# Attention phase: zero-padded low-order query operand, softmax denominators spread by PE transpose instead of a DRAM round trip, shorter output combine

A Trainium2 kernel in Tile, reviewed for correctness before it was run.

## The reference

~~~python
import jax, jax.numpy as jnp
from jax import lax
import numpy as np
D_MODEL = 1024
BATCH = 1
SEQ = 4096
DEPTH = 1
CHUNK = 64
N_LEFT_CHUNKS = 8
BAND = (N_LEFT_CHUNKS + 1) * CHUNK
MIX_WIDTH = D_MODEL
ATTN_WIDTH = MIX_WIDTH // 2
HEAD_DIM = 64
N_HEADS = ATTN_WIDTH // HEAD_DIM
REL_CLIP = 256
POOL_WIDTH = MIX_WIDTH - ATTN_WIDTH
POOL_WINDOWS = (2, 4, 8, 16)
N_POOL_GROUPS = len(POOL_WINDOWS)
POOL_GROUP = POOL_WIDTH // N_POOL_GROUPS
IN_WIDTH = 3 * ATTN_WIDTH + POOL_WIDTH + MIX_WIDTH
EPS = 1e-6
NEG_INF = -1e30
kernel_name = "hybrid_chunk_attn_pool_block"
def rms_norm(x, g):
    xf = x.astype(jnp.float32)
    y = xf * lax.rsqrt(jnp.mean(xf * xf, axis=-1, keepdims=True) + EPS)
    return (y * g.astype(jnp.float32)).astype(x.dtype)
def chunk_attention(q, k, v, rel_bias):
    B, S, H, Dh = q.shape
    n_chunks = S // CHUNK
    pad = N_LEFT_CHUNKS * CHUNK
    kp = jnp.pad(k, ((0, 0), (pad, 0), (0, 0), (0, 0)))
    vp = jnp.pad(v, ((0, 0), (pad, 0), (0, 0), (0, 0)))
    a = jnp.arange(CHUNK)[:, None]
    j = jnp.arange(BAND)[None, :]
    rel = j - pad - a
    idx = jnp.clip(rel, -REL_CLIP, REL_CLIP) + REL_CLIP
    bias = rel_bias.astype(jnp.float32)[:, idx]
    scale = HEAD_DIM ** -0.5
    band_offsets = jnp.arange(BAND) - pad
    def one_chunk(n):
        start = n * CHUNK
        qn = lax.dynamic_slice_in_dim(q, start, CHUNK, axis=1)
        kn = lax.dynamic_slice_in_dim(kp, start, BAND, axis=1)
        vn = lax.dynamic_slice_in_dim(vp, start, BAND, axis=1)
        s = jnp.einsum('bqhd,bkhd->bhqk', qn, kn).astype(jnp.float32) * scale + bias[None]
        valid = (start + band_offsets) >= 0
        s = jnp.where(valid[None, None, None, :], s, NEG_INF)
        p = jax.nn.softmax(s, axis=-1).astype(vn.dtype)
        return jnp.einsum('bhqk,bkhd->bqhd', p, vn)
    out = lax.map(one_chunk, jnp.arange(n_chunks))
    return jnp.transpose(out, (1, 0, 2, 3, 4)).reshape(B, S, H * Dh)
def multiscale_pool(u, w_pool, pool_scale):
    B, S, _ = u.shape
    uf = u.astype(jnp.float32).reshape(B, S, N_POOL_GROUPS, POOL_GROUP)
    cs = jnp.concatenate([jnp.zeros((B, 1, N_POOL_GROUPS, POOL_GROUP), jnp.float32),
                          jnp.cumsum(uf, axis=1)], axis=1)
    t = jnp.arange(S)[:, None]
    win = jnp.array(POOL_WINDOWS, dtype=jnp.int32)[None, :]
    lo = jnp.maximum(t + 1 - win, 0)
    cnt = jnp.minimum(t + 1, win).astype(jnp.float32)
    g_idx = jnp.arange(N_POOL_GROUPS)[None, :]
    window_sum = cs[:, 1:] - cs[:, lo, g_idx]
    mixed = window_sum / cnt[None, :, :, None] - uf
    y = jnp.einsum('bsgi,gio->bsgo', mixed.astype(u.dtype), w_pool)
    return y.reshape(B, S, POOL_WIDTH) * pool_scale
def setup_inputs(seed: int = 0) -> dict:
    key = jax.random.key(seed)
    ks = jax.random.split(key, 12)
    f32 = jnp.float32
    x = jax.random.normal(ks[0], (BATCH, SEQ, D_MODEL), f32)
    c = jax.random.normal(ks[1], (BATCH, D_MODEL), f32)
    norm_g = 1.0 + 0.02 * jax.random.normal(ks[2], (DEPTH, D_MODEL), f32)
    w_ada = 0.5 * D_MODEL ** -0.5 * jax.random.normal(ks[3], (DEPTH, D_MODEL, 3 * D_MODEL), f32)
    b_ada = 0.02 * jax.random.normal(ks[4], (DEPTH, 3 * D_MODEL), f32)
    w_in = D_MODEL ** -0.5 * jax.random.normal(ks[5], (DEPTH, D_MODEL, IN_WIDTH), f32)
    q_norm_g = 1.0 + 0.02 * jax.random.normal(ks[6], (DEPTH, HEAD_DIM), f32)
    k_norm_g = 1.0 + 0.02 * jax.random.normal(ks[7], (DEPTH, HEAD_DIM), f32)
    rel_bias = 0.5 * jax.random.normal(ks[8], (DEPTH, N_HEADS, 2 * REL_CLIP + 1), f32)
    w_pool = POOL_GROUP ** -0.5 * jax.random.normal(ks[9], (DEPTH, N_POOL_GROUPS, POOL_GROUP, POOL_GROUP), f32)
    pool_scale = 1.0 + 0.02 * jax.random.normal(ks[10], (DEPTH, POOL_WIDTH), f32)
    w_out = MIX_WIDTH ** -0.5 * jax.random.normal(ks[11], (DEPTH, MIX_WIDTH, D_MODEL), f32)
    return {"x": x, "c": c, "norm_g": norm_g, "w_ada": w_ada, "b_ada": b_ada,
            "w_in": w_in, "q_norm_g": q_norm_g, "k_norm_g": k_norm_g,
            "rel_bias": rel_bias, "w_pool": w_pool, "pool_scale": pool_scale,
            "w_out": w_out}
def reference(x, c, norm_g, w_ada, b_ada, w_in, q_norm_g, k_norm_g, rel_bias,
              w_pool, pool_scale, w_out):
    B, S, _ = x.shape
    for l in range(DEPTH):
        mod = c @ w_ada[l] + b_ada[l]
        shift, scale, gate = jnp.split(mod, 3, axis=-1)
        h = rms_norm(x, norm_g[l]) * (1.0 + scale[:, None, :]) + shift[:, None, :]
        proj = h @ w_in[l]
        o1 = ATTN_WIDTH
        o2 = 2 * ATTN_WIDTH
        o3 = 3 * ATTN_WIDTH
        o4 = o3 + POOL_WIDTH
        q = rms_norm(proj[..., :o1].reshape(B, S, N_HEADS, HEAD_DIM), q_norm_g[l])
        k = rms_norm(proj[..., o1:o2].reshape(B, S, N_HEADS, HEAD_DIM), k_norm_g[l])
        v = proj[..., o2:o3].reshape(B, S, N_HEADS, HEAD_DIM)
        u = proj[..., o3:o4]
        z = proj[..., o4:]
        a_out = chunk_attention(q, k, v, rel_bias[l])
        p_out = multiscale_pool(u, w_pool[l], pool_scale[l])
        y = jnp.concatenate([a_out, p_out], axis=-1) * jax.nn.silu(z)
        x = x + gate[:, None, :] * (y @ w_out[l])
    return x
_drawn_inputs = setup_inputs
def setup_inputs(seed=0):
    import zlib
    import numpy as np
    out = dict(_drawn_inputs(seed))
    spreads = {}
    factors = {'norm_g': 7.117,
     'b_ada': 3.612,
     'q_norm_g': 8.0,
     'k_norm_g': 8.0,
     'rel_bias': 6.399,
     'pool_scale': 8.0}
    for name, (base, spread) in spreads.items():
        noise = np.random.default_rng([zlib.crc32(name.encode()), seed]).standard_normal(out[name].shape)
        drawn = base * np.exp(spread * noise) if base else spread * noise
        out[name] = __import__('jax').numpy.asarray(drawn.astype(out[name].dtype))
    for name, factor in factors.items():
        out[name] = (out[name] * factor).astype(out[name].dtype)
    return out
~~~

## The kernel before

This version passed the check below.

~~~python
from contextlib import ExitStack
import numpy as np
import concourse.bass as bass
import concourse.tile as tile
from concourse import mybir
from concourse._compat import with_exitstack
from concourse.masks import make_identity
F32 = mybir.dt.float32
F32R = mybir.dt.float32r
BF16 = mybir.dt.bfloat16
I32 = mybir.dt.int32
AF = mybir.ActivationFunctionType
ALU = mybir.AluOpType
AX = mybir.AxisListType
PSUM = bass.MemoryType.PSUM
DRAM = bass.MemoryType.DRAM
P = 128
D = 1024
S = 4096
KT = D // P
SG = 512
NSG = S // SG
NB = SG // P
H = 8
HD = 64
HP = 4
WIN = 640
LOOK = 1
RLB = 2
EPS = 1e-6
NEG = 1e30
C_C, C_NG, C_BA, C_PS, C_GQ, C_GK, C_END = 0, 8, 16, 40, 44, 45, 46
def merge(*lists):
    items = []
    for n, l in enumerate(lists):
        for i, f in enumerate(l):
            items.append(((i + 0.5) / len(l), n, i, f))
    items.sort(key=lambda t: t[:3])
    for t in items:
        t[3]()
@with_exitstack
def block_kernel(ctx, tc, x, xT, par, crow, w_adaT, w_in, w_uT, bias, w_pool, w_out, rcnt, out):
    nc = tc.nc
    ctx.enter_context(nc.allow_non_contiguous_dma(reason="small columns"))
    const = ctx.enter_context(tc.tile_pool(name="const", bufs=1))
    dram = ctx.enter_context(tc.tile_pool(name="dram", bufs=1, space=DRAM))
    w1 = ctx.enter_context(tc.tile_pool(name="w1", bufs=12))
    sh = ctx.enter_context(tc.tile_pool(name="b_h", bufs=3))
    pp = ctx.enter_context(tc.tile_pool(name="pp", bufs=2, space=PSUM))
    hT_d = [dram.tile([NB, P, KT, P], F32, name=f"hT_d{i}") for i in range(NSG)]
    gz_d = [dram.tile([4, P, SG], F32, name=f"gz_d{i}") for i in range(NSG)]
    yT_d = [dram.tile([NB, P, KT, P], F32, name=f"yT_d{i}") for i in range(NSG)]
    rs_d = [dram.tile([1, SG], F32, name=f"rs_d{i}") for i in range(NSG)]
    rl_d = [dram.tile([1, SG], F32, name=f"rl_d{i}") for i in range(4)]
    gate_d = dram.tile([1, D], F32, name="gate_d")
    ident = const.tile([P, P], F32, name="ident")
    make_identity(nc, ident)
    pt = const.tile([P, C_END], F32, name="pt")
    nc.sync.dma_start(pt, par)
    wi = w_in.rearrange("(k p) n -> p k n", p=P)
    xTv = xT.rearrange("(k p) t -> p k t", p=P)
    wo = w_out.rearrange("(k p) n -> p k n", p=P)
    def rsqrt(pool, src, n, inv_n, tag, eng=None):
        v = pool.tile([P, n], F32, name=f"{tag}v", tag=f"{tag}v", bufs=2)
        y = pool.tile([P, n], F32, name=f"{tag}y", tag=f"{tag}y", bufs=2)
        w = pool.tile([P, n], F32, name=f"{tag}w", tag=f"{tag}w", bufs=2)
        nc.vector.tensor_scalar(v, src, inv_n, EPS, op0=ALU.mult, op1=ALU.add)
        nc.vector.tensor_scalar(w.bitcast(I32), v.bitcast(I32), 1, None, op0=ALU.logical_shift_right)
        nc.vector.tensor_scalar(y.bitcast(I32), w.bitcast(I32), -1, 0x5F3759DF, op0=ALU.mult, op1=ALU.add)
        for _ in range(3):
            if eng is not None:
                eng.tensor_tensor(w, y, y, op=ALU.mult)
                eng.tensor_tensor(w, w, v, op=ALU.mult)
                eng.tensor_scalar(w, w, -0.5, 1.5, op0=ALU.mult, op1=ALU.add)
                eng.tensor_tensor(y, w, y, op=ALU.mult)
                continue
            nc.vector.scalar_tensor_tensor(w, y, -0.5, y, op0=ALU.mult, op1=ALU.mult)
            nc.vector.tensor_tensor(w, w, v, op=ALU.mult)
            nc.vector.scalar_tensor_tensor(y, w, 1.5, y, op0=ALU.add, op1=ALU.mult)
        return y
    def split(hi, lo, raw, eng):
        nc.scalar.copy(hi, raw)
        eng.tensor_tensor(lo, raw, hi.bitcast(F32), op=ALU.subtract)
    hq = {}
    NBLK = S // P
    def load_h(src, key, b, half, eng=None):
        sg, i = divmod(b, NB)
        raw = sh.tile([P, 4, P], F32, name="bhr", bufs=2)
        nc.sync.dma_start(raw, src[sg][i, :, half * 4 : half * 4 + 4, :])
        a_ = sh.tile([P, 4, P], F32R, name="bhh")
        l_ = sh.tile([P, 4, P], F32R, name="bhl")
        split(a_, l_, raw, eng or nc.gpsimd)
        for k in range(4):
            hq[key, half * 4 + k] = (a_[:, k, :], l_[:, k, :])
    WB = {}
    def load_wqkv(ph, part, stage, eng):
        q0 = ph * 256
        if part == 0:
            for j in range(KT // 2):
                a_ = w1.tile([P, 2, 512], F32R, name="w")
                b_ = w1.tile([P, 2, 512], F32R, name="w")
                for t in range(2):
                    s_ = stage()
                    r0 = (2 * j + t) * P
                    nc.sync.dma_start(
                        s_.rearrange("p (a n) -> p a n", a=2),
                        w_in[r0 : r0 + P, 0:1024].rearrange("p (a n) -> p a n", a=2)[:, :, q0 : q0 + 256],
                    )
                    split(a_[:, t, :], b_[:, t, :], s_, eng)
                    WB[ph, 0, 2 * j + t] = (a_[:, t, :], b_[:, t, :])
        else:
            for j in range(KT // 4):
                a_ = w1.tile([P, 4, 256], F32R, name="w")
                b_ = w1.tile([P, 4, 256], F32R, name="w")
                for t in range(2):
                    s_ = stage()
                    sv = s_.rearrange("p (a n) -> p a n", a=2)
                    k = 4 * j + 2 * t
                    nc.sync.dma_start(sv, wi[:, k : k + 2, 1024 + q0 : 1280 + q0])
                    split(a_[:, 2 * t : 2 * t + 2, :], b_[:, 2 * t : 2 * t + 2, :], sv, eng)
                    for q in range(2):
                        WB[ph, 1, k + q] = (a_[:, 2 * t + q, :], b_[:, 2 * t + q, :])
    with ExitStack() as ca:
        w2 = ca.enter_context(tc.tile_pool(name="a_w", bufs=12))
        wc = ca.enter_context(tc.tile_pool(name="a_c", bufs=1))
        xp = ca.enter_context(tc.tile_pool(name="a_x", bufs=4))
        hp = ca.enter_context(tc.tile_pool(name="a_h", bufs=9))
        st = ca.enter_context(tc.tile_pool(name="a_st", bufs=2))
        pp2 = ca.enter_context(tc.tile_pool(name="a_pp", bufs=4, space=PSUM))
        ptp = ca.enter_context(tc.tile_pool(name="a_pt", bufs=2, space=PSUM))
        xn, rbs = {}, {}
        def load_x(sg):
            ssq = st.tile([P, NB], F32, name="ssq")
            xs = []
            for b in range(NB):
                xt = xp.tile([P, D], F32, name="xt")
                t0 = sg * SG + b * P
                nc.sync.dma_start(xt, x[t0 : t0 + P, :])
                if sg == 0:
                    junk = xp.tile([P, D], BF16, name="rb", tag="rb", bufs=1)
                else:
                    junk = sh.tile([P, D], BF16, name="bhh", tag="bhh")
                nc.scalar.activation(junk, xt, AF.Square, accum_out=ssq[:, b : b + 1])
                xs.append(xt)
            r = rsqrt(st, ssq, NB, 1.0 / D, "rx")
            if sg == 0:
                for b in range(NB):
                    if b % 2:
                        nc.scalar.activation(xs[b], xs[b], AF.Copy, scale=r[:, b : b + 1])
                    else:
                        nc.vector.tensor_scalar(xs[b], xs[b], r[:, b : b + 1], None, op0=ALU.mult)
                xn[sg] = xs
                return
            nc.sync.dma_start(rs_d[sg].rearrange("o (b p) -> p (o b)", p=P), r)
            rb = xp.tile([P, SG], F32, name="rb", bufs=1)
            nc.sync.dma_start(rb, rs_d[sg].broadcast_to([P, SG]))
            rbs[sg] = rb
        mod = const.tile([P, 24], F32, name="mod")
        gcol = const.tile([P, KT], F32, name="gcol")
        psc = pt[:, C_PS : C_PS + 4]
        cb = wc.tile([P, D], F32, name="cb")
        def ada(pool, n):
            s_ = pool.tile([P, D], F32, name="xt" if pool is xp else "w_s")
            nc.sync.dma_start(s_, w_adaT[n * P : (n + 1) * P, :])
            acc = st.tile([P, 1], F32, name="acc", bufs=4)
            nc.vector.tensor_tensor_reduce(
                out=s_, in0=s_, in1=cb, scale=1.0, scalar=0.0, op0=ALU.mult, op1=ALU.add, accum_out=acc
            )
            nc.vector.tensor_tensor(mod[:, n : n + 1], acc, pt[:, C_BA + n : C_BA + n + 1], op=ALU.add)
        turn = [0]
        def a_stage():
            turn[0] += 1
            t = ("bhh", "bhl")[turn[0] % 2]
            return sh.tile([P, 512], F32, name=t, tag=t)
        G0 = [2560, 1536, 2048]
        WA = {}
        uv = w_uT.rearrange("(g i) k -> i g k", i=P)
        wph = wc.tile([P, 4, P], F32R, name="wph")
        wpl = wc.tile([P, 4, P], F32R, name="wpl")
        def load_wpool():
            s_ = a_stage().rearrange("p (g o) -> p g o", g=4)
            nc.sync.dma_start(s_, w_pool.rearrange("g i o -> i g o"))
            split(wph, wpl, s_, nc.gpsimd)
        WH = {}
        def fold_wu(k):
            j, t = divmod(k, 2)
            if t == 0:
                pool = w1 if j < 2 else w2
                WH[j] = (pool.tile([P, 2, 512], F32R, name="w"), pool.tile([P, 2, 512], F32R, name="w"))
            s_ = a_stage().rearrange("p (g k) -> p g k", g=4)
            nc.sync.dma_start(s_, uv[:, :, k * P : (k + 1) * P])
            a_ = wc.tile([P, 4, P], F32R, name="wuh", bufs=2)
            b_ = wc.tile([P, 4, P], F32R, name="wul", bufs=2)
            split(a_, b_, s_, nc.gpsimd)
            ps = ptp.tile([P, SG], F32, name="xtp")
            for g in range(4):
                o = ps[:, g * P : (g + 1) * P]
                nc.tensor.matmul(o, a_[:, g, :], wph[:, g, :], start=True, stop=False)
                nc.tensor.matmul(o, a_[:, g, :], wpl[:, g, :], start=False, stop=False)
                nc.tensor.matmul(o, b_[:, g, :], wph[:, g, :], start=False, stop=True)
            hi, lo = WH[j][0][:, t, :], WH[j][1][:, t, :]
            split(hi, lo, ps, nc.vector)
            WA[1, k] = (hi, lo)
        def load_wa(g, j):
            pool = w1 if (g == 0 or (g == 1 and j < 2)) else w2
            a_ = pool.tile([P, 2, 512], F32R, name="w")
            b_ = pool.tile([P, 2, 512], F32R, name="w")
            for t in range(2):
                s_ = a_stage()
                nc.sync.dma_start(s_, wi[:, 2 * j + t, G0[g] : G0[g] + 512])
                split(a_[:, t, :], b_[:, t, :], s_, nc.gpsimd if g == 0 else nc.vector)
                WA[g, 2 * j + t] = (a_[:, t, :], b_[:, t, :])
        order = [("zp", g) for g in range(4)] + [("u", g) for g in (3, 2, 1, 0)] + [("za", g) for g in range(4)]
        GI = {"zp": 0, "u": 1, "za": 2}
        hT = {}
        def prep(sg, j):
            xt = xp.tile([P, 2, SG], F32, name="xt")
            nc.sync.dma_start(xt, xTv[:, 2 * j : 2 * j + 2, sg * SG : (sg + 1) * SG])
            for t in range(2):
                k = 2 * j + t
                raw = xt[:, t, :]
                nc.gpsimd.tensor_tensor(raw, raw, rbs[sg], op=ALU.mult)
                nc.vector.tensor_scalar(
                    raw, raw, gcol[:, k : k + 1], mod[:, k : k + 1], op0=ALU.mult, op1=ALU.add
                )
                a_ = hp.tile([P, SG], F32R, name="hhi")
                l_ = hp.tile([P, SG], F32R, name="hlo")
                split(a_, l_, raw, nc.vector)
                nc.sync.dma_start(
                    hT_d[sg][:, :, k, :].rearrange("b p t -> p b t"), raw.rearrange("p (b t) -> p b t", b=NB)
                )
                hT[sg, k] = (a_, l_)
        def trans(sg, k):
            b_ = ptp.tile([P, SG], F32, name="xtp")
            for b in range(NB):
                nc.tensor.transpose(
                    out=b_[:, b * P : (b + 1) * P], in_=xn[sg][b][:, k * P : (k + 1) * P], identity=ident
                )
            raw = sh.tile([P, SG], F32, name="bhr", tag="bhr", bufs=2)
            nc.scalar.activation(
                raw, b_, AF.Identity, scale=gcol[:, k : k + 1], bias=mod[:, k : k + 1]
            )
            a_ = hp.tile([P, SG], F32R, name="hhi")
            l_ = hp.tile([P, SG], F32R, name="hlo")
            split(a_, l_, raw, nc.gpsimd)
            nc.sync.dma_start(
                hT_d[sg][:, :, k, :].rearrange("b p t -> p b t"), raw.rearrange("p (b t) -> p b t", b=NB)
            )
            hT[sg, k] = (a_, l_)
        gzs = {}
        def proj(sg, n, k, ps):
            kind, g = order[n]
            a_, l_ = hT[sg, k]
            wh, wl = WA[GI[kind], k]
            cs = slice(g * P, (g + 1) * P)
            nc.tensor.matmul(ps, wh[:, cs], a_, start=k == 0, stop=False)
            nc.tensor.matmul(ps, wh[:, cs], l_, start=False, stop=False)
            nc.tensor.matmul(ps, wl[:, cs], a_, start=False, stop=k == KT - 1)
        def evac(sg, n, ps):
            kind, g = order[n]
            if kind != "u":
                z_ = wk.tile([P, SG], F32, name="gz", bufs=5)
                nc.scalar.activation(z_, ps, AF.Sigmoid)
                nc.vector.tensor_tensor(z_, z_, ps, op=ALU.mult)
                if kind == "za":
                    nc.sync.dma_start(gz_d[sg][g], z_)
                else:
                    gzs[g] = z_
                return
            u = wk.tile([P, SG + 16], F32, name="u")
            nc.gpsimd.tensor_copy(u[:, 0:16], halo[g])
            nc.scalar.copy(u[:, 16:], ps)
            nc.gpsimd.tensor_copy(halo[g], u[:, SG : SG + 16])
            prev, w = u, 1
            E = SG + 16
            for _ in range(g + 1):
                nx = wk.tile([P, E], F32, name="win")
                lo = 2 * w - 1
                nc.vector.tensor_tensor(nx[:, lo:E], prev[:, lo:E], prev[:, lo - w : E - w], op=ALU.add)
                prev, w = nx, 2 * w
            if sg == 0:
                f = wk.tile([P, 16], F32, name="first")
                nc.vector.tensor_tensor(f, prev[:, 16:32], rc[:, g, :], op=ALU.mult)
            m = prev[:, 16:]
            nc.vector.scalar_tensor_tensor(m, prev[:, 16:], 1.0 / w, u[:, 16:], op0=ALU.mult, op1=ALU.subtract)
            if sg == 0:
                nc.vector.tensor_tensor(m[:, 0:16], f, u[:, 16:32], op=ALU.subtract)
            y = wk.tile([P, SG], F32, name="yp")
            nc.vector.scalar_tensor_tensor(y, m, psc[:, g : g + 1], gzs.pop(g), op0=ALU.mult, op1=ALU.mult)
            store_y(sg, 4 + g, y)
        def store_y(sg, k, y):
            nc.sync.dma_start(
                yT_d[sg][:, :, k, :].rearrange("b p t -> p b t"), y.rearrange("p (b t) -> p b t", b=NB)
            )
        nc.sync.dma_start(cb, crow.broadcast_to([P, D]))
        first = [pp.tile([P, SG], F32, name="ps") for _ in range(2)]
        first += [pp2.tile([P, SG], F32, name="aps") for _ in range(4)]
        with tc.tile_pool(name="a_ada", bufs=4) as ap_:
            ada(ap_, 0)
            ada(ap_, 8)
            with tc.high_priority():
                load_x(0)
            load_wpool()
            for k in range(KT):
                if k % 2 == 0:
                    load_wa(0, k // 2)
                if k > 0:
                    ada(ap_, k)
                    ada(ap_, 8 + k)
                nc.vector.scalar_tensor_tensor(
                    gcol[:, k : k + 1], mod[:, 8 + k : 9 + k], 1.0, pt[:, C_NG + k : C_NG + k + 1],
                    op0=ALU.add, op1=ALU.mult,
                )
                trans(0, k)
                for n in range(4):
                    proj(0, n, k, first[n])
                fold_wu(k)
                for n in range(4, 6):
                    proj(0, n, k, first[n])
        wk = ca.enter_context(tc.tile_pool(name="a_wk", bufs=2))
        rc = wc.tile([P, 4, 16], F32, name="rc")
        nc.sync.dma_start(rc, rcnt)
        halo = [wc.tile([P, 16], F32, name=f"halo{g}") for g in range(4)]
        for g in range(4):
            nc.gpsimd.memset(halo[g], 0.0)
        for sg in range(NSG):
            nxt = sg + 1 < NSG
            for n in range(12):
                if n == 4 and nxt:
                    load_x(sg + 1)
                if sg == 0 and n < 6:
                    ps = first[n]
                    if n >= 2:
                        load_wa(2, n - 2)
                else:
                    ps = pp.tile([P, SG], F32, name="ps") if n % 2 else pp2.tile([P, SG], F32, name="aps")
                    for k in range(KT):
                        proj(sg, n, k, ps)
                        if nxt and n == 11 and k % 2 == 0:
                            prep(sg + 1, k // 2)
                evac(sg, n, ps)
                if not nxt and n == 3:
                    load_wqkv(0, 0, lambda: a_stage(), nc.vector)
                if not nxt and n == 9:
                    for half in range(2):
                        load_h(hT_d, (0, 0), 0, half, nc.vector)
                if not nxt and n == 7:
                    load_wqkv(0, 1, lambda: a_stage(), nc.vector)
            if not nxt:
                for j in range(8):
                    ada(xp, 16 + j)
                nc.sync.dma_start(gate_d.rearrange("o (j p) -> p (o j)", p=P), mod[:, 16:24])
    op = ctx.enter_context(tc.tile_pool(name="b_qk", bufs=6))
    WO = {}
    gate = {}
    def load_wo(n, j, pool, stage):
        a_ = pool.tile([P, 2, 512], F32R, name="w")
        b_ = pool.tile([P, 2, 512], F32R, name="w")
        for t in range(2):
            s_ = stage()
            nc.sync.dma_start(s_, wo[:, 2 * j + t, n * 512 : n * 512 + 512])
            split(a_[:, t, :], b_[:, t, :], s_, nc.gpsimd)
            WO[n, 2 * j + t] = (a_[:, t, :], b_[:, t, :])
    def out_items(key, b, ns, after=None):
        items = []
        hold = {}
        def one(n, k):
            if k == 0:
                hold[n] = pp.tile([P, SG], F32, name="ps")
                if n == ns[0]:
                    xr = hold["x"] = {}
                    for m in ns:
                        xr[m] = op.tile([P, 512], F32, name="qkr")
                        nc.sync.dma_start(xr[m], x[b * P : (b + 1) * P, m * 512 : (m + 1) * 512])
            ps = hold[n]
            a_, l_ = hq[key, k]
            wh, wl = WO[n, k]
            nc.tensor.matmul(ps, a_, wh, start=k == 0, stop=False)
            nc.tensor.matmul(ps, a_, wl, start=False, stop=False)
            nc.tensor.matmul(ps, l_, wh, start=False, stop=k == KT - 1)
            if n == ns[-1] and k in (3, 7) and after is not None:
                load_h(yT_d, *after, k // 4)
            if k == KT - 1:
                ot = op.tile([P, 512], F32, name="qkr")
                nc.vector.tensor_tensor(ot, ps, gate[n], op=ALU.mult)
                xr = hold["x"][n]
                (nc.vector if key[0] != "o" else nc.gpsimd).tensor_tensor(ot, ot, xr, op=ALU.add)
                nc.sync.dma_start(out[b * P : (b + 1) * P, n * 512 : (n + 1) * 512], ot)
        for n in ns:
            for k in range(KT):
                items.append(lambda n=n, k=k: one(n, k))
        return items
    with ExitStack() as cb:
        bp = cb.enter_context(tc.tile_pool(name="b_bias", bufs=1))
        kp = cb.enter_context(tc.tile_pool(name="b_k", bufs=1))
        vp = cb.enter_context(tc.tile_pool(name="b_v", bufs=14))
        qp = cb.enter_context(tc.tile_pool(name="b_q", bufs=2))
        sp = cb.enter_context(tc.tile_pool(name="b_s", bufs=8))
        wk = cb.enter_context(tc.tile_pool(name="b_wk", bufs=2))
        st = cb.enter_context(tc.tile_pool(name="b_st", bufs=4))
        psp = cb.enter_context(tc.tile_pool(name="b_ps", bufs=1, space=PSUM))
        ptp = cb.enter_context(tc.tile_pool(name="b_pt", bufs=3, space=PSUM))
        pop = cb.enter_context(tc.tile_pool(name="b_po", bufs=1, space=PSUM))
        nb = {}
        def load_bias(ph, h):
            t_ = bp.tile([P, WIN], F32, name=f"nb{h}")
            nc.sync.dma_start(t_, bias[ph * HP + h])
            nc.gpsimd.tensor_scalar(t_, t_, -1.0, None, op0=ALU.mult)
            nc.gpsimd.memset(t_[0:64, 576:640], NEG)
            nc.gpsimd.memset(t_[64:128, 0:64], NEG)
            nb[ph, h] = t_
        gqn = bp.tile([P, 1], F32, name="gqn")
        nc.vector.tensor_scalar(gqn, pt[:, C_GQ : C_GQ + 1], -0.125, None, op0=ALU.mult)
        gk = pt[:, C_GK : C_GK + 1]
        ring = [kp.tile([P, 3 * SG], F32R, name=f"kr{h}") for h in range(HP)]
        def slot(ph, sg):
            return (ph * NSG + sg) % 3
        Vt, QK, QS, QL = {}, {}, {}, {}
        def proj_items(ph, b, after=None):
            items = []
            hold = {}
            def chunk(c, k):
                if k == 0:
                    hold[c] = pp.tile([P, SG], F32, name="ps")
                ps = hold[c][:, 0:512] if c == 0 else hold[c][:, 0:256]
                a_, l_ = hq[(ph, b), k]
                wh, wl = WB[ph, c, k]
                nc.tensor.matmul(ps, a_, wh, start=k == 0, stop=False)
                nc.tensor.matmul(ps, a_, wl, start=False, stop=False)
                nc.tensor.matmul(ps, l_, wh, start=False, stop=k == KT - 1)
                if k == KT - 1:
                    if c == 0:
                        evac_qk(ps)
                    else:
                        evac_v(ps)
                if c == 1 and k in (3, 7) and after is not None:
                    load_h(*after, k // 4, nc.vector if ph == 0 and b < 5 else None)
            def evac_qk(ps):
                raw = op.tile([P, 512], F32, name="qkr")
                nc.scalar.copy(raw, ps)
                sq = wk.tile([P, 512], F32, name="sq", bufs=1)
                nc.gpsimd.tensor_tensor(sq, raw, raw, op=ALU.mult)
                ssq = st.tile([P, 8], F32, name="ssq")
                nc.vector.tensor_reduce(ssq, sq.rearrange("p (a b) -> p a b", b=HD), axis=AX.X, op=ALU.add)
                r = rsqrt(st, ssq, 8, 1.0 / HD, "rq", nc.gpsimd)
                r3 = raw.rearrange("p (a b) -> p a b", b=HD)
                nc.gpsimd.tensor_tensor(r3, r3, r.unsqueeze(2).broadcast_to([P, 8, HD]), op=ALU.mult)
                QK[ph, b] = raw
            def evac_v(ps):
                v = vp.tile([P, 2, 2, P], F32R, name="v")
                pv = ps.rearrange("p (q e d) -> p q e d", q=2, e=2)
                for e in range(2):
                    hi = v[:, :, e, e * HD : (e + 1) * HD]
                    lo = v[:, :, e, (1 - e) * HD : (2 - e) * HD]
                    split(hi, lo, pv[:, :, e, :], nc.vector)
                Vt[ph, b] = v
            for c in range(2):
                for k in range(KT):
                    items.append(lambda c=c, k=k: chunk(c, k))
            return items
        def tq_items(ph, sg):
            def tq(which, pair):
                ps = ptp.tile([P, SG], F32, name="ptps")
                c0 = which * 256 + pair * P
                for i in range(NB):
                    nc.tensor.transpose(
                        out=ps[:, i * P : (i + 1) * P], in_=QK[ph, sg * NB + i][:, c0 : c0 + P], identity=ident
                    )
                if which == 0:
                    ql = qp.tile([P, SG], F32R, name=f"ql{pair}")
                    QL[ph, sg, pair] = ql
                for e in range(2):
                    s0 = slice(e * HD, e * HD + HD)
                    s1 = slice((1 - e) * HD, (1 - e) * HD + HD)
                    if which == 0:
                        qs = qp.tile([P, SG], F32R, name=f"qs{pair}{e}")
                        nc.scalar.activation(qs[s0], ps[s0], AF.Copy, scale=gqn[s0])
                        nc.scalar.activation(qs[s1], ps[s0], AF.Copy, scale=gqn[s0])
                        nc.vector.scalar_tensor_tensor(
                            ql[s0], ps[s0], gqn[s0], qs[s0].bitcast(F32), op0=ALU.mult, op1=ALU.subtract
                        )
                        QS[ph, sg, 2 * pair + e] = qs
                    else:
                        sl = slot(ph, sg) * SG
                        ks = ring[2 * pair + e][:, sl : sl + SG]
                        nc.scalar.activation(ks[s0], ps[s0], AF.Copy, scale=gk[s0])
                        nc.vector.scalar_tensor_tensor(
                            ks[s1], ps[s0], gk[s0], ks[s0].bitcast(F32), op0=ALU.mult, op1=ALU.subtract
                        )
            return [lambda w=w, p=p: tq(w, p) for p in range(2) for w in range(2)]
        Pt, Ot, Ls, rlb = {}, {}, {}, {}
        def s1_items(ph, sg, h):
            def one(i):
                pr, e = divmod(h, 2)
                rows = slice(e * HD, e * HD + HD)
                ps = psp.tile([P, 1024], F32, name="sps")
                qc = slice(i * P, (i + 1) * P)
                sl = slot(ph, sg)
                s0 = i * P
                if sg > 0 and sl > 0:
                    k0 = (sl - 1) * SG + i * P
                    s0 = SG - WIN // 2
                    parts = [(s0, k0, WIN // 2), (SG, k0 + WIN // 2, WIN // 2)]
                else:
                    parts = [(SG, sl * SG, (i + 1) * P)]
                    if sg > 0:
                        parts.insert(0, (i * P, slot(ph, sg - 1) * SG + i * P, SG - i * P))
                ks = ring[h]
                for pos, k0, n in parts:
                    o = ps[:, pos : pos + n]
                    nc.tensor.matmul(o, QS[ph, sg, h][:, qc], ks[:, k0 : k0 + n], start=True, stop=False)
                    nc.tensor.matmul(o, QL[ph, sg, pr][rows, qc], ks[rows, k0 : k0 + n], start=False, stop=True)
                w0 = 0 if sg > 0 else 512 - i * P
                p_ = sp.tile([P, WIN], F32, name="p")
                mx = st.tile([P, 1], F32, name="mx")
                nc.vector.tensor_tensor_reduce(
                    out=p_[:, w0:WIN],
                    in0=ps[:, s0 + w0 : s0 + WIN],
                    in1=nb[ph, h][:, w0:WIN],
                    scale=1.0,
                    scalar=3e38,
                    op0=ALU.add,
                    op1=ALU.min,
                    accum_out=mx,
                )
                if i == 0:
                    Ls[ph, sg, h] = st.tile([P, NB], F32, name="ls")
                ls = Ls[ph, sg, h][:, i : i + 1]
                nc.scalar.activation(p_[:, w0:WIN], p_[:, w0:WIN], AF.Exp, scale=-1.0, bias=mx, accum_out=ls)
                if i == NB - 1:
                    rl = st.tile([P, NB], F32, name="rl")
                    nc.vector.reciprocal(rl, Ls[ph, sg, h])
                    rd = rl_d[h]
                    nc.sync.dma_start(rd.rearrange("o (b p) -> p (o b)", p=P), rl)
                    if e == 0:
                        rlb[pr] = wk.tile([P, SG], F32, name="rlb", bufs=RLB)
                    nc.sync.dma_start(rlb[pr][rows], rd.broadcast_to([HD, SG]))
                    if e == 1:
                        g_ = rlb[pr]
                        gl = wk.tile([P, SG], F32, name="gzb", bufs=1)
                        nc.sync.dma_start(gl, gz_d[sg][ph * 2 + pr])
                        nc.gpsimd.tensor_tensor(g_, g_, gl, op=ALU.mult)
                Pt[ph, sg, h, i] = p_
            return [lambda i=i: one(i) for i in range(NB)]
        def s2_items(ph, sg, h):
            js = [0, 1, 2, 3] if sg == 0 else [-1, 0, -2, -3, 1, -4, 2, 3]
            pts = {}
            pr, e = divmod(h, 2)
            hold = {}
            def tr(j):
                ilo, ihi = max(j, 0), min(j + 4, 3)
                ps = ptp.tile([P, SG], F32, name="ptps")
                for i in range(ilo, ihi + 1):
                    w = (j - i + 4) * P
                    nc.tensor.transpose(
                        out=ps[:, i * P : (i + 1) * P], in_=Pt[ph, sg, h, i][:, w : w + P], identity=ident
                    )
                r = slice(ilo * P, (ihi + 1) * P)
                a_ = wk.tile([P, SG], F32R, name="pth", bufs=3)
                l_ = wk.tile([P, SG], F32R, name="ptl", bufs=3)
                nc.scalar.copy(a_[:, r], ps[:, r])
                nc.vector.tensor_tensor(l_[:, r], ps[:, r], a_[:, r].bitcast(F32), op=ALU.subtract)
                pts[j] = (a_, l_, r)
            def pv(n):
                j = js[n]
                if n == 0:
                    hold["o"] = pop.tile([P, SG], F32, name="ops")
                o = hold["o"]
                a_, l_, r = pts.pop(j)
                v = Vt[ph, sg * NB + j][:, pr, e, :]
                last = n == len(js) - 1
                nc.tensor.matmul(o[:, r], v, a_[:, r], start=n == 0, stop=False, skip_group_check=True)
                nc.tensor.matmul(o[:, r], v, l_[:, r], start=False, stop=last, skip_group_check=True)
                if last:
                    fin(o)
            def fin(o):
                if e == 0:
                    Ot[pr] = wk.tile([P, SG], F32, name="osum", bufs=1)
                s0 = slice(e * HD, e * HD + HD)
                s1 = slice((1 - e) * HD, (1 - e) * HD + HD)
                t_ = wk.tile([P, SG], F32, name="oshift", bufs=1)
                nc.scalar.copy(t_[s0], o[s1])
                nc.vector.tensor_tensor(Ot[pr][s0], o[s0], t_[s0], op=ALU.add)
                if e == 1:
                    g_ = rlb[pr]
                    nc.gpsimd.tensor_tensor(Ot[pr], Ot[pr], g_, op=ALU.mult)
                    store_y(sg, ph * 2 + pr, Ot[pr])
            n = len(js)
            seq = [lambda m=m: tr(js[m]) for m in range(LOOK)]
            for m in range(n):
                if m + LOOK < n:
                    seq.append(lambda m=m: tr(js[m + LOOK]))
                seq.append(lambda m=m: pv(m))
            return seq
        units = [(ph, sg, h) for ph in range(2) for sg in range(NSG) for h in range(HP)]
        stage = lambda: sh.tile([P, 512], F32, name="bhr", tag="bhr", bufs=2)
        seq = [(ph, b) for ph in range(2) for b in range(NBLK)]
        NOUT = 12
        outs = [("o", b) for b in range(NOUT)]
        chain = [(hT_d, kb, kb[1]) for kb in seq] + [(yT_d, ko, ko[1]) for ko in outs]
        after = {chain[i][1]: chain[i + 1] for i in range(len(chain) - 1)}
        after[outs[-1]] = (yT_d, ("r", NOUT), NOUT)
        plan = {u: [] for u in range(-1, 64)}
        for b in range(6):
            plan[-1].append((0, b))
        for u in range(26):
            plan[u].append((0, u + 6))
        for u, bs in ((27, (0,)), (28, (1, 2)), (29, (3,)), (30, (4,)), (31, (5,))):
            plan[u] += [(1, b) for b in bs]
        for u in range(32, 58):
            plan[u].append((1, u - 26))
        for n, ko in enumerate(outs):
            plan[58 + n // 2].append(ko)
        for h in range(HP):
            load_bias(0, h)
        def block_items(kb):
            if kb[0] == "o":
                return out_items(kb, kb[1], [0], after[kb][1:] if kb in after else None)
            nx = after.get(kb)
            if nx is not None and nx[1][0] == "o":
                nx = None
            if nx is not None:
                nx = (nx[0], nx[1], nx[2])
            it = proj_items(*kb, after=nx)
            if kb[1] >= 4 and kb[1] % 4 == 0:
                for n, f in enumerate(tq_items(kb[0], kb[1] // 4 - 1)):
                    it.insert((2 if kb != (0, 4) else 9) + (5 if kb != (0, 4) else 3) * n, f)
            return it
        for u in range(-1, 64):
            if u >= 28 and u < 32:
                load_bias(1, u - 28)
            work = [f for kb in plan[u] for f in block_items(kb)]
            none = lambda: None
            if u in (26, 58):
                work = [none] * 6 + [f for t in tq_items(u // 58, NSG - 1) for f in (t, none, none)] + work
            if u == 27:
                work = [none] * 20 + work
            if u == 58:
                load_h(yT_d, outs[0], 0, 0)
                load_h(yT_d, outs[0], 0, 1)
            if u < 0:
                for f in work:
                    f()
                merge(s1_items(*units[0]))
                continue
            s1 = s1_items(*units[u + 1]) if u + 1 < 64 else []
            merge(s2_items(*units[u]), s1, work)
            if u == 25:
                load_wqkv(1, 0, stage, nc.gpsimd)
                load_wqkv(1, 1, stage, nc.vector)
            if u == 57:
                for n in range(2):
                    gate[n] = ring[n][:, SG : 2 * SG].bitcast(F32)
                    nc.sync.dma_start(gate[n], gate_d[:, n * 512 : (n + 1) * 512].broadcast_to([P, 512]))
                for j in range(KT // 2):
                    load_wo(0, j, w1, stage)
                for j in range(2):
                    load_wo(1, j, w1, stage)
    with ExitStack() as cd:
        w3 = cd.enter_context(tc.tile_pool(name="d_w", bufs=4))
        gp = cd.enter_context(tc.tile_pool(name="d_g", bufs=1))
        stage = lambda: sh.tile([P, 512], F32, name="bhr", tag="bhr", bufs=2)
        for n in range(2):
            gate[n] = gp.tile([P, 512], F32, name=f"gate{n}")
            nc.sync.dma_start(gate[n], gate_d[:, n * 512 : (n + 1) * 512].broadcast_to([P, 512]))
        rest = [("r", b, [0]) for b in range(NOUT, NOUT + 4)]
        rest += [("r", b, [0, 1]) for b in range(NOUT + 4, NBLK)] + [("s", b, [1]) for b in range(NOUT + 4)]
        for i, (t, b, ns) in enumerate(rest):
            nx = None
            if i + 1 < len(rest):
                t2, b2, _ = rest[i + 1]
                nx = ((t2, b2), b2)
            for f in out_items((t, b), b, ns, nx):
                f()
            if i in (1, 2):
                load_wo(1, i + 1, w3, stage)
def kernel(**inputs):
    import concourse.bacc as _bacc
    from concourse.bass_utils import run_bass_kernel_spmd as _run
    a = {k: np.asarray(v) for k, v in inputs.items()}
    col = lambda v: np.ascontiguousarray(v.reshape(-1, P).T)
    par = np.concatenate(
        [
            col(a["c"][0]),
            col(a["norm_g"][0]),
            col(a["b_ada"][0]),
            col(a["pool_scale"][0]),
            np.tile(a["q_norm_g"][0], 2).reshape(P, 1),
            np.tile(a["k_norm_g"][0], 2).reshape(P, 1),
        ],
        axis=1,
    )
    rel = np.arange(WIN)[None, :] - 512 - np.arange(P)[:, None]
    idx = np.clip(rel, -256, 256) + 256
    bias = a["rel_bias"][0][:, idx]
    cnt = np.minimum(np.arange(1, 17)[None, :], np.array([2, 4, 8, 16])[:, None]).astype(np.float32)
    rcnt = np.broadcast_to((np.float32(1.0) / cnt)[None], (P, 4, 16))
    arrays = {
        "x": a["x"][0],
        "xT": a["x"][0].T,
        "par": par,
        "crow": a["c"],
        "w_adaT": a["w_ada"][0].T,
        "w_in": a["w_in"][0],
        "w_uT": a["w_in"][0][:, 1536:2048].T,
        "bias": bias,
        "w_pool": a["w_pool"][0],
        "w_out": a["w_out"][0],
        "rcnt": rcnt,
    }
    arrays = {f"in_{k}_dram": np.ascontiguousarray(v) for k, v in arrays.items()}
    nc = _bacc.Bacc("TRN2", target_bir_lowering=False, num_devices=1)
    args = [
        nc.dram_tensor(k, v.shape, mybir.dt.from_np(v.dtype), kind="ExternalInput").ap() for k, v in arrays.items()
    ]
    args.append(nc.dram_tensor("out_0_dram", (S, D), F32, kind="ExternalOutput").ap())
    with tile.TileContext(nc, schedule_with_timeline_sim=True) as tc:
        block_kernel(tc, *args)
    r = _run(nc, [arrays], core_ids=[0])
    return r.results[0]["out_0_dram"].reshape(1, S, D)
~~~

## The change

The change removes the DRAM round trip that spread each head's softmax reciprocals across partitions. The reciprocals stay in SBUF, and a broadcast PE transpose turns them into a [128, 512] PSUM tile that is multiplied into the gate. The low-order query correction moves to persistent per-head tiles whose unused half is zero, so the correction matmul runs over all 128 rows with the same operand layout as the main one. The two output halves are then added straight out of PSUM, which drops a ScalarE copy, and `gzb` and `osum` get a second buffer for overlap.

~~~diff
--- before.py
+++ after.py
@@ -50,9 +50,8 @@
     hT_d = [dram.tile([NB, P, KT, P], F32, name=f"hT_d{i}") for i in range(NSG)]
     gz_d = [dram.tile([4, P, SG], F32, name=f"gz_d{i}") for i in range(NSG)]
     yT_d = [dram.tile([NB, P, KT, P], F32, name=f"yT_d{i}") for i in range(NSG)]
     rs_d = [dram.tile([1, SG], F32, name=f"rs_d{i}") for i in range(NSG)]
-    rl_d = [dram.tile([1, SG], F32, name=f"rl_d{i}") for i in range(4)]
     gate_d = dram.tile([1, D], F32, name="gate_d")
     ident = const.tile([P, P], F32, name="ident")
     make_identity(nc, ident)
     pt = const.tile([P, C_END], F32, name="pt")
@@ -412,8 +411,13 @@
         gqn = bp.tile([P, 1], F32, name="gqn")
         nc.vector.tensor_scalar(gqn, pt[:, C_GQ : C_GQ + 1], -0.125, None, op0=ALU.mult)
         gk = pt[:, C_GK : C_GK + 1]
         ring = [kp.tile([P, 3 * SG], F32R, name=f"kr{h}") for h in range(HP)]
+        qlo = [[kp.tile([P, SG], F32R, name=f"ql{h}_{i}") for i in range(2)] for h in range(HP)]
+        for h in range(HP):
+            z = slice((1 - h % 2) * HD, (2 - h % 2) * HD)
+            for t_ in qlo[h]:
+                nc.gpsimd.memset(t_[z].bitcast(F32), 0.0)
         def slot(ph, sg):
             return (ph * NSG + sg) % 3
         Vt, QK, QS, QL = {}, {}, {}, {}
         def proj_items(ph, b, after=None):
@@ -465,21 +469,20 @@
                 for i in range(NB):
                     nc.tensor.transpose(
                         out=ps[:, i * P : (i + 1) * P], in_=QK[ph, sg * NB + i][:, c0 : c0 + P], identity=ident
                     )
-                if which == 0:
-                    ql = qp.tile([P, SG], F32R, name=f"ql{pair}")
-                    QL[ph, sg, pair] = ql
                 for e in range(2):
                     s0 = slice(e * HD, e * HD + HD)
                     s1 = slice((1 - e) * HD, (1 - e) * HD + HD)
                     if which == 0:
                         qs = qp.tile([P, SG], F32R, name=f"qs{pair}{e}")
                         nc.scalar.activation(qs[s0], ps[s0], AF.Copy, scale=gqn[s0])
                         nc.scalar.activation(qs[s1], ps[s0], AF.Copy, scale=gqn[s0])
+                        ql = qlo[2 * pair + e][(ph * NSG + sg) % 2]
                         nc.vector.scalar_tensor_tensor(
                             ql[s0], ps[s0], gqn[s0], qs[s0].bitcast(F32), op0=ALU.mult, op1=ALU.subtract
                         )
+                        QL[ph, sg, 2 * pair + e] = ql
                         QS[ph, sg, 2 * pair + e] = qs
                     else:
                         sl = slot(ph, sg) * SG
                         ks = ring[2 * pair + e][:, sl : sl + SG]
@@ -491,9 +494,8 @@
         Pt, Ot, Ls, rlb = {}, {}, {}, {}
         def s1_items(ph, sg, h):
             def one(i):
                 pr, e = divmod(h, 2)
-                rows = slice(e * HD, e * HD + HD)
                 ps = psp.tile([P, 1024], F32, name="sps")
                 qc = slice(i * P, (i + 1) * P)
                 sl = slot(ph, sg)
                 s0 = i * P
@@ -508,9 +510,9 @@
                 ks = ring[h]
                 for pos, k0, n in parts:
                     o = ps[:, pos : pos + n]
                     nc.tensor.matmul(o, QS[ph, sg, h][:, qc], ks[:, k0 : k0 + n], start=True, stop=False)
-                    nc.tensor.matmul(o, QL[ph, sg, pr][rows, qc], ks[rows, k0 : k0 + n], start=False, stop=True)
+                    nc.tensor.matmul(o, QL[ph, sg, h][:, qc], ks[:, k0 : k0 + n], start=False, stop=True)
                 w0 = 0 if sg > 0 else 512 - i * P
                 p_ = sp.tile([P, WIN], F32, name="p")
                 mx = st.tile([P, 1], F32, name="mx")
                 nc.vector.tensor_tensor_reduce(
@@ -527,20 +529,11 @@
                     Ls[ph, sg, h] = st.tile([P, NB], F32, name="ls")
                 ls = Ls[ph, sg, h][:, i : i + 1]
                 nc.scalar.activation(p_[:, w0:WIN], p_[:, w0:WIN], AF.Exp, scale=-1.0, bias=mx, accum_out=ls)
                 if i == NB - 1:
-                    rl = st.tile([P, NB], F32, name="rl")
-                    nc.vector.reciprocal(rl, Ls[ph, sg, h])
-                    rd = rl_d[h]
-                    nc.sync.dma_start(rd.rearrange("o (b p) -> p (o b)", p=P), rl)
                     if e == 0:
-                        rlb[pr] = wk.tile([P, SG], F32, name="rlb", bufs=RLB)
-                    nc.sync.dma_start(rlb[pr][rows], rd.broadcast_to([HD, SG]))
-                    if e == 1:
-                        g_ = rlb[pr]
-                        gl = wk.tile([P, SG], F32, name="gzb", bufs=1)
-                        nc.sync.dma_start(gl, gz_d[sg][ph * 2 + pr])
-                        nc.gpsimd.tensor_tensor(g_, g_, gl, op=ALU.mult)
+                        rlb[pr] = st.tile([P, 2, NB], F32, name="rl")
+                    nc.vector.reciprocal(rlb[pr][:, e, :], Ls[ph, sg, h])
                 Pt[ph, sg, h, i] = p_
             return [lambda i=i: one(i) for i in range(NB)]
         def s2_items(ph, sg, h):
             js = [0, 1, 2, 3] if sg == 0 else [-1, 0, -2, -3, 1, -4, 2, 3]
@@ -572,26 +565,36 @@
                 nc.tensor.matmul(o[:, r], v, a_[:, r], start=n == 0, stop=False, skip_group_check=True)
                 nc.tensor.matmul(o[:, r], v, l_[:, r], start=False, stop=last, skip_group_check=True)
                 if last:
                     fin(o)
+            def scales():
+                gl = hold["g"] = wk.tile([P, SG], F32, name="gzb", bufs=2)
+                nc.sync.dma_start(gl, gz_d[sg][ph * 2 + pr])
+                ps = ptp.tile([P, SG], F32, name="ptps")
+                for i in range(NB):
+                    nc.tensor.transpose(
+                        out=ps[:, i * P : (i + 1) * P],
+                        in_=rlb[pr][:, :, i : i + 1].broadcast_to([P, 2, HD]),
+                        identity=ident,
+                    )
+                nc.vector.tensor_tensor(gl, ps, gl, op=ALU.mult)
             def fin(o):
                 if e == 0:
-                    Ot[pr] = wk.tile([P, SG], F32, name="osum", bufs=1)
+                    Ot[pr] = wk.tile([P, SG], F32, name="osum", bufs=2)
                 s0 = slice(e * HD, e * HD + HD)
                 s1 = slice((1 - e) * HD, (1 - e) * HD + HD)
-                t_ = wk.tile([P, SG], F32, name="oshift", bufs=1)
-                nc.scalar.copy(t_[s0], o[s1])
-                nc.vector.tensor_tensor(Ot[pr][s0], o[s0], t_[s0], op=ALU.add)
+                nc.vector.tensor_tensor(Ot[pr][s0], o[s0], o[s1], op=ALU.add)
                 if e == 1:
-                    g_ = rlb[pr]
-                    nc.gpsimd.tensor_tensor(Ot[pr], Ot[pr], g_, op=ALU.mult)
+                    nc.gpsimd.tensor_tensor(Ot[pr], Ot[pr], hold["g"], op=ALU.mult)
                     store_y(sg, ph * 2 + pr, Ot[pr])
             n = len(js)
             seq = [lambda m=m: tr(js[m]) for m in range(LOOK)]
             for m in range(n):
                 if m + LOOK < n:
                     seq.append(lambda m=m: tr(js[m + LOOK]))
                 seq.append(lambda m=m: pv(m))
+                if e == 1 and m == n // 2 - 1:
+                    seq.append(scales)
             return seq
         units = [(ph, sg, h) for ph in range(2) for sg in range(NSG) for h in range(HP)]
         stage = lambda: sh.tile([P, 512], F32, name="bhr", tag="bhr", bufs=2)
         seq = [(ph, b) for ph in range(2) for b in range(NBLK)]
~~~

## The check

The check is the build for the chip, then a run in the instruction-level simulator with its race detector on. The run must end, and the outputs must be finite and agree with the reference within bounds. The ways it can end:

A. it passes
B. a data race: two accesses to the same memory (SBUF, PSUM or DRAM) that nothing orders, a PSUM bank conflict among them
C. a semaphore race: a wait that different increments can meet, or an increment or clear that is not ordered with a wait and can change what the wait sees
D. deadlock or hang: instructions wait on each other for ever, whether the build finds the cycle, the simulator stops, or the run times out
E. NaN or inf turns up in an output or on the way
F. wrong values: finite, but they differ from the reference by more than the check allows
G. a read of memory that was never written or still holds another tile's data, or an access out of bounds
H. the build refuses the kernel: no space, an operand or instruction that the hardware rules do not allow, or a check of the builder such as low-precision accumulation
I. the chip stops the program with an error

## The review, before the run

**SBUF space (least trusted).** The attention scope opens its pools on top of `const`, `w1`, `b_h` and `b_qk`. Bytes per partition before the change:
- `const` is about 0.8 KB, `w1` is 12 × 4096 = 49152, and `b_h` is (2+3+3) × 2048 = 16384.
- `b_qk` is 6 × 2048 = 12288, and `b_bias` is 4 × 2560 = 10240.
- `b_k` is 4 × 6144 = 24576, and `b_v` is 14 × 2048 = 28672.
- `b_q` is 6 names × 2 × 2048 = 24576, and `b_s` is 8 × 2560 = 20480.
- `b_wk` is 24576: `sq` 1, `rlb` 2, `gzb` 1, `pth` 3, `ptl` 3, `osum` 1 and `oshift` 1, at 2048 each.
- `b_st` is about 0.7 KB.

The total is about 212,500 bytes. The Trainium skill's SBUF page gives 224 KiB per partition less 16 KiB of descriptor scratch, about 208 KiB or 212,992 bytes. The old version fits with roughly half a kilobyte to spare. The projection phase sums to about 211,000 by the same method, so both phases look tuned to that limit.

The change moves these amounts:
- `qlo = [[kp.tile([P, SG], F32R, name=f"ql{h}_{i}") ...` makes eight names in a `bufs=1` pool, adding 16384.
- The old `ql{pair}` tiles go, saving 2 × 2 × 2048 = 8192.
- `rlb` saves 4096 and `oshift` saves 2048.
- `gzb` and `osum` at `bufs=2` add 4096.

The net is +6144, which gives about 218,600 bytes, or 213.5 KiB. That is about 5.5 KiB over. No other pool shrinks, and all of these pools are open together. The small tiles are too few for padding rules to change the result.

**Two PSUM inputs.** `nc.vector.tensor_tensor(Ot[pr][s0], o[s0], o[s1], op=ALU.add)` reads both operands from `ops`. The PSUM page says a VectorE instruction may take at most one tensor input from PSUM, and that the second of two is read as zeros without an error. The old code staged `o[s1]` through `t_` in SBUF, which obeyed the rule. If space were no obstacle, this line could be refused by a checker. It could also lose the `o[s1]` half, which holds the V low-order correction, or pass in a model that lacks the rule.

**Operand form of the transpose.** `in_=rlb[pr][:, :, i : i + 1].broadcast_to([P, 2, HD])` is a three-dimensional, zero-step stationary operand with a [128, 128] output. The element count matches and partitions come from dim 0. Only a strict shape check could object.

**`qlo` zeros.** `nc.gpsimd.memset(t_[z].bitcast(F32), 0.0)` covers the half that `ql[s0]` never writes: z is 64..127 for even heads and 0..63 for odd heads. Every row is therefore initialised. The zero rows cancel the `ks[s1]` low part, so the product equals the old row-sliced one. Writing through an F32 view of a float32r operand is a small builder risk.

**`qlo` reuse.** The index `(ph * NSG + sg) % 2` alternates through the phase change (7, then 8). Tile orders each rewrite after the readers from two groups earlier.

**Reciprocals.** `rl` is first written at e=0 and its second column at e=1. `scales` runs only for e=1, in the unit after that s1, so both columns exist. The interleaved next s1 uses the other `pr`. Four buffers are enough.

**Gate.** `gl` is loaded from the right `gz_d` slice, multiplied by one PSUM operand, and read in `fin` through `hold["g"]`. `scales` is placed at `n // 2 - 1`, before the last `pv`.

**PSUM.** `pp` 2, `sps` 2, `ptps` 3 and `ops` 1 make 8 banks. `scales` takes a `ptps` slot and releases it after one multiply, so no cycle appears.

**DRAM and semaphores.** Removing `rl_d` removes hazards. Tile makes all semaphores, and nothing is set by hand.

**Numerics.** The reciprocal spread is a product with the identity. Row e·64+d gets head e's value, matching the layout of `Ot`.

The budget is the first obstacle, and the two-PSUM add is a second fault behind it.

A 6%, B 1%, C 0.5%, D 1%, E 0.5%, F 6%, G 1%, H 83.5%, I 0.5%

Forecast: H

## The result

The version was refused by the build.

~~~text
AssertionError: tensor_tensor: in0 and in1 cannot both be in PSUM; an instruction reads at most one non-scalar input from PSUM (copy one to SBUF first)
  line 40, in merge: t[3]()
  line 594, in <lambda>: seq.append(lambda m=m: pv(m))
  line 568, in pv: fin(o)
  line 585, in fin: nc.vector.tensor_tensor(Ot[pr][s0], o[s0], o[s1], op=ALU.add)
~~~

## The repair

A later version passed the same check. Against the failing version:

~~~diff
--- before.py
+++ after.py
@@ -412,7 +412,7 @@
         nc.vector.tensor_scalar(gqn, pt[:, C_GQ : C_GQ + 1], -0.125, None, op0=ALU.mult)
         gk = pt[:, C_GK : C_GK + 1]
         ring = [kp.tile([P, 3 * SG], F32R, name=f"kr{h}") for h in range(HP)]
-        qlo = [[kp.tile([P, SG], F32R, name=f"ql{h}_{i}") for i in range(2)] for h in range(HP)]
+        qlo = [[kp.tile([P, SG], F32R, name=f"ql{h}_{i}") for i in range(2 if h == HP - 1 else 1)] for h in range(HP)]
         for h in range(HP):
             z = slice((1 - h % 2) * HD, (2 - h % 2) * HD)
             for t_ in qlo[h]:
@@ -477,7 +477,7 @@
                         qs = qp.tile([P, SG], F32R, name=f"qs{pair}{e}")
                         nc.scalar.activation(qs[s0], ps[s0], AF.Copy, scale=gqn[s0])
                         nc.scalar.activation(qs[s1], ps[s0], AF.Copy, scale=gqn[s0])
-                        ql = qlo[2 * pair + e][(ph * NSG + sg) % 2]
+                        ql = qlo[2 * pair + e][(ph * NSG + sg) % len(qlo[2 * pair + e])]
                         nc.vector.scalar_tensor_tensor(
                             ql[s0], ps[s0], gqn[s0], qs[s0].bitcast(F32), op0=ALU.mult, op1=ALU.subtract
                         )
@@ -531,8 +531,10 @@
                 nc.scalar.activation(p_[:, w0:WIN], p_[:, w0:WIN], AF.Exp, scale=-1.0, bias=mx, accum_out=ls)
                 if i == NB - 1:
                     if e == 0:
-                        rlb[pr] = st.tile([P, 2, NB], F32, name="rl")
-                    nc.vector.reciprocal(rlb[pr][:, e, :], Ls[ph, sg, h])
+                        rlb[pr] = wk.tile([P, NB, 2, HD], F32, name="rlx", bufs=1)
+                    rl = st.tile([P, NB], F32, name="rl")
+                    nc.vector.reciprocal(rl, Ls[ph, sg, h])
+                    nc.gpsimd.tensor_copy(rlb[pr][:, :, e, :], rl.unsqueeze(2).broadcast_to([P, NB, HD]))
                 Pt[ph, sg, h, i] = p_
             return [lambda i=i: one(i) for i in range(NB)]
         def s2_items(ph, sg, h):
@@ -573,16 +575,17 @@
                 for i in range(NB):
                     nc.tensor.transpose(
                         out=ps[:, i * P : (i + 1) * P],
-                        in_=rlb[pr][:, :, i : i + 1].broadcast_to([P, 2, HD]),
+                        in_=rlb[pr][:, i].rearrange("p e d -> p (e d)"),
                         identity=ident,
                     )
                 nc.vector.tensor_tensor(gl, ps, gl, op=ALU.mult)
             def fin(o):
                 if e == 0:
-                    Ot[pr] = wk.tile([P, SG], F32, name="osum", bufs=2)
+                    Ot[pr] = wk.tile([P, SG], F32, name="osum", bufs=1)
                 s0 = slice(e * HD, e * HD + HD)
                 s1 = slice((1 - e) * HD, (1 - e) * HD + HD)
-                nc.vector.tensor_tensor(Ot[pr][s0], o[s0], o[s1], op=ALU.add)
+                nc.scalar.copy(Ot[pr][s0], o[s1])
+                nc.vector.tensor_tensor(Ot[pr][s0], o[s0], Ot[pr][s0], op=ALU.add)
                 if e == 1:
                     nc.gpsimd.tensor_tensor(Ot[pr], Ot[pr], hold["g"], op=ALU.mult)
                     store_y(sg, ph * 2 + pr, Ot[pr])
~~~

## Which parts matter

Each of these was run through the same check:

- only the part of the repair at lines 582 to 585 (from `Ot[pr] = wk.tile([P, SG], F32, name="osum", bufs=2)`) of the failing version: was refused by the build ("AssertionError: matmul: the stationary operand (lhsT) lowers to [[8, 128], [4, 2], [0, 64]], which must be a [K, M] pattern with exactly one free dimension (got 3 dims including the partition dim); slice or rearrange lhsT so its free dims merge (the compiler back end: "RHS AP can only have one free dimension") /   line 722, in kernel: block_kernel(tc, *args) /   line 651, in block_kernel: merge(s2_items(*units[u]), s1, work)")
- the repair without its part at lines 415 to 415 (from `qlo = [[kp.tile([P, SG], F32R, name=f"ql{h}_{i}") for i in range(2)] f`) of the failing version: was refused by the build ("ValueError: Not enough space for pool "b_wk" with 22 kb per partition, max_allocated=0 in MemoryType.SB. There was 17 kb per partition left /   Pool allocated at kernel.py:398 /   line 724, in kernel: block_kernel(tc, *args)")
- the repair without its part at lines 480 to 480 (from `ql = qlo[2 * pair + e][(ph * NSG + sg) % 2]`) of the failing version: was refused by the build ("IndexError: list index out of range /   line 653, in block_kernel: merge(s2_items(*units[u]), s1, work) /   line 40, in merge: t[3]()")
- the repair without its part at lines 534 to 535 (from `rlb[pr] = st.tile([P, 2, NB], F32, name="rl")`) of the failing version: was refused by the build ("ValueError: Input dims and shape must have the same length. input_dims = [["p"], ["e"], ["d"]], input_shape = [128, 4] /   line 722, in kernel: block_kernel(tc, *args) /   line 651, in block_kernel: merge(s2_items(*units[u]), s1, work)")
- the repair without its part at lines 576 to 576 (from `in_=rlb[pr][:, :, i : i + 1].broadcast_to([P, 2, HD]),`) of the failing version: was refused by the build ("ValueError: Cannot broadcast to fewer dimensions /   line 724, in kernel: block_kernel(tc, *args) /   line 653, in block_kernel: merge(s2_items(*units[u]), s1, work)")
- only the part of the repair at lines 415 to 415 (from `qlo = [[kp.tile([P, SG], F32R, name=f"ql{h}_{i}") for i in range(2)] f`) of the failing version: was refused by the build, as before

## Why

The refused line is in `fin`:

`nc.vector.tensor_tensor(Ot[pr][s0], o[s0], o[s1], op=ALU.add)`

`o` is the tile `ops` from the PSUM pool `b_po`, so both inputs of one VectorE instruction lie in PSUM. The builder asserts that an instruction reads at most one non-scalar input from PSUM. The old code copied `o[s1]` to the SBUF tile `oshift` on ScalarE and added that copy, which left one PSUM input.

**When it is reached.** Trip u = -1 emits projection work, the first query and key transposes and scores, but no `s2_items`. Trip u = 0 merges `s2_items(*units[0])`, which is (0, 0, 0). There `js` has four entries, so `pv(3)` is last and calls `fin` with e = 0. The assertion is raised while this code emits its instructions, before any simulation.

**Two further build faults stand behind it.**

1. The transpose input `rlb[pr][:, :, i : i + 1].broadcast_to([P, 2, HD])`. With only lines 582 to 585 repaired, the build refused it as a stationary operand `[[8, 128], [4, 2], [0, 64]]`. The step 4 is NB between the two heads, and the step 0 repeats each value 64 times. These two free dimensions cannot merge into one. `scales` runs only for e = 1, so it first comes at u = 1, after the failing `fin`.

2. SBUF space. The repair without line 415 was refused because `b_wk` needs 22 kb and 17 kb is left. In that run `b_wk` holds eleven 2048-byte slots: `sq` 1, `rlx` 1, `gzb` 2, `pth` 3, `ptl` 3, `osum` 1. The failing version also has eleven, with `osum` at 2 and no `rlx`, and the same eight `qlo` tiles. It would therefore be short by the same amount. That is inferred, since the failing version stopped earlier.

**The repair.** It has three parts:
- Lines 582 to 585 cure the reported fault. ScalarE copies `o[s1]` into `Ot[pr][s0]`, and VectorE then adds `o[s0]` to it, with one PSUM input. The single-part run shows the assertion gone.
- Lines 534 to 535 and 576 belong together. GpSimd writes the repeated reciprocals into a dense tile `rlx`, and the transpose reads a slice that merges to one free dimension. Dropping either one makes the shapes disagree, as two runs show.
- Lines 415 and 480 belong together. Five `qlo` tiles in place of eight save 6144 bytes, and the index follows each list's length. Line 415 alone left the original refusal in place. Line 480 left out gave an IndexError.

Only head 3 keeps two `qlo` tiles, and the code gives a reason. At u = 2 the work includes block 8, whose `tq_items` rewrite the queries for sg = 1. The same merge emits `s1_items` for (0, 0, 3), which still read head 3's tile for sg = 0. The scores of heads 0 to 2 were emitted in earlier trips. One tile for head 3 was not run.

All three parts are cures, and none only silences a check. The change of `osum` from two buffers to one offsets the 2048 bytes of `rlx`. No run separates it from the new copy. By the sums it is needed: the 17 kb left plus the 6 kb saved on `qlo` is 23 kb, and `b_wk` with two `osum` buffers would take 24 kb.

## On a chip

Yes, if a builder let the add through: the Trainium skill's PSUM page says trn2 reads the second PSUM input of a VectorE instruction as zeros and reports no error. By the layout in `evac_v`, `o[s1]` holds the product with the low-order part of V, so that correction would be lost silently; how large the error would be is not shown.

## The review in hindsight

The letter H was right, and the review named the refused line together with the rule it breaks. It got the order wrong: "The budget is the first obstacle, and the two-PSUM add is a second fault behind it." That assumed the space check comes before instruction checks. The build stopped at the add during emission.

The space sum itself was sound. It gave about 5.5 KiB over, and the run without line 415 found 22 kb wanted against 17 kb left.

The real miss is the transpose operand: "Only a strict shape check could object." The review noted that the operand has three dimensions and a zero step, then set that aside because the element count matched. The tile `[P, 2, NB]` gives free steps 4 and 0, which cannot merge. A run refused exactly that, so, counting the inferred space shortage, three faults were present and only two were treated as serious.

## What to carry to other kernels

When a change drops a staging copy, list the memory of every tensor input of the instruction that remains: a VectorE instruction may take at most one tensor input from PSUM (pointer scalars do not count). When a broadcast view becomes a matmul or transpose operand, write out its steps; outside `perf_mode=DoubleRow` the stationary operand needs exactly one free dimension after merging, so as a stationary operand a view whose free steps do not merge, like the 4 and 0 here, must first be sliced, rearranged or copied into a tile where they do. In a kernel whose SBUF is nearly full, redo the pool sums for every added tile, and expect one refusal to hide others behind it.
